# A change to a kernel

A Trainium2 kernel in raw Bass. Each change is traced through the code before it is run; then its result is given, and at the end why.

## The inputs

From the reference program:

~~~python
D_MODEL = 1024
BATCH = 1
SEQ = 256
DEPTH = 1
CHUNK = 64
N_MEM = 256
EPS = 1e-6
SB_HEADS = 8
SB_HEAD_DIM = 64
SB_WIDTH = SB_HEADS * SB_HEAD_DIM
SB_Q_BLOCK = 128
GDN_HEADS = 4
GDN_HEAD_DIM = 128
GDN_WIDTH = GDN_HEADS * GDN_HEAD_DIM
CONV_WIDTH = 4
X_HEADS = 4
X_HEAD_DIM = D_MODEL // X_HEADS
PEER_HEADS = 8
PEER_KEYS = 128
PEER_EXPERTS = PEER_KEYS * PEER_KEYS
PEER_TOPK = 16
PEER_QDIM = 256
PEER_TOKEN_BLOCK = 128
IN_SPLIT_SIZES = (SB_WIDTH, SB_WIDTH, SB_WIDTH, GDN_WIDTH, GDN_WIDTH, GDN_WIDTH, GDN_WIDTH,
                  GDN_HEADS, GDN_HEADS, D_MODEL, D_MODEL)
IN_COLS = 3 * SB_WIDTH + 4 * GDN_WIDTH + 2 * GDN_HEADS + 2 * D_MODEL
GLA_HEADS = 4
GLA_DK = 128
GLA_DV = 128
GLA_LOWRANK = 16
GLA_TAU = 16.0
GLA_QK = GLA_HEADS * GLA_DK
GLA_V = GLA_HEADS * GLA_DV
SGU_GROUPS = 4
SGU_GROUP_DIM = 128
SGU_BLOCK = 128
SGU_W = SGU_GROUPS * SGU_GROUP_DIM
PEER_DKEY = 256
PEER_NKEYS = 128
PEER_EXPERTS_2 = PEER_NKEYS * PEER_NKEYS
def setup_inputs(seed=0):
    out = dict(first_inputs(seed))
    for name, value in second_inputs(seed + 1).items():
        if name != "x":
            out[name + "_2"] = value
    return out
def setup_inputs(seed=0):
    import zlib
    import numpy as np
    out = dict(_drawn_inputs(seed))
    spreads = {}
    factors = {'g_cross': 3.327,
     'g_mem': 2.79,
     'gla_norm_g_2': 67.424,
     'sgu_ln_g_2': 154.462,
     'sgu_ln_b_2': 156.218,
     'sgu_b_2': 74.261,
     'g_peer': 3.065,
     'norm2_g_2': 21.175}
    for name, (base, spread) in spreads.items():
        noise = np.random.default_rng([zlib.crc32(name.encode()), seed]).standard_normal(out[name].shape)
        drawn = base * np.exp(spread * noise) if base else spread * noise
        out[name] = __import__('jax').numpy.asarray(drawn.astype(out[name].dtype))
    for name, factor in factors.items():
        out[name] = (out[name] * factor).astype(out[name].dtype)
    return out
~~~

## The kernel

This version passes the check below. Parts that the changes do not touch are left out, as marked.

~~~python
import numpy as np
import concourse.bass as bass
from concourse import mybir
from contextlib import ExitStack
F32 = mybir.dt.float32
F32R = mybir.dt.float32r
U32 = mybir.dt.uint32
ALU = mybir.AluOpType
ACT = mybir.ActivationFunctionType
AX = mybir.AxisListType
D = 1024
WR = 4
UR = 8
FD = 384
# ... lines 15 to 21 stand in the diff
EPS = 1e-6
NEG = -1e30
# ... lines 24 to 58 left out
    def up(self, *step):
        self.count += self.by
        self.values[step] = self.count
        return self.handle, self.by
    def at(self, *step):
        return self.handle, self.values.get(step, 1) if Signal.counting else self.values[step]
# ... lines 65 to 72 left out
    def take(self, use, *freed):
        n = self.n
        self.n += 1
        self.turn[use] = n
        self.freed.append(freed)
        old = self.freed[n - len(self.places)] if n >= len(self.places) else ()
        return self.place(use), [s.at(*step) for s, *step in old]
    def index(self, use):
        return (self.turn.get(use, 0) if Signal.counting else self.turn[use]) % len(self.places)
    def place(self, use):
        return self.places[self.index(use)]
# ... lines 84 to 86 left out
        beat = next(s, None)
# ... lines 88 to 91 left out
        beat = next(first[2], None)
# ... lines 93 to 97 left out
    def wait_ge(self, *a):
        return self
    def then_inc(self, *a):
        return self
# ... lines 102 to 105 left out
    max = max_index = match_replace = dma_start = indirect_dma_start = matmul
def P1(n):
# ... lines 108 to 127 stand in the diff
        with ExitStack() as early:
            se = lambda name: early.enter_context(nc.sbuf_tensor(name, [128, 2048], F32R))
# ... lines 130 to 134 left out
        BIG = sb("big_sb", [128, 32768])
# ... lines 136 to 139 left out
        NT = sb("nt_sb", [128, 4096])
# ... lines 141 to 153 left out
        GATE = sb("gate_sb", [128, 2, 128])
        H = sb("h_sb", [128, 128])
# ... lines 156 to 159 left out
        banks = [NP[:, 0:512], NP[:, 512:1024]] + [ctx.enter_context(nc.psum_tensor(f"bank{i}", [128, 512], F32)) for i in range(2, 8)]
        cm = lambda i: CST[:, i * 128:(i + 1) * 128]
# ... lines 162 to 167 stand in the diff
        hcol = lambda c, h: c[:, h:h + 1]
        f32 = lambda ap: ap.bitcast(F32)
# ... lines 170 to 172 left out
        def small(n, *name):
            if name not in columns:
                columns[name] = sum(c[1] for c in columns.values()), n
# ... lines 176 to 193 left out
        SQ = [r4(ROW[:, 0:512]), r4(R[:, 4096:4608])]
        SK = r4(R[:, 4608:5632])
# ... lines 196 to 208 left out
        GM = BIG[:, :].rearrange("p (b c t) -> p b c t", b=2, c=128)
# ... lines 210 to 219 left out
        GLU = {1: ACT.Gelu, 2: ACT.Gelu_apprx_tanh}
# ... lines 221 to 225 left out
        HB = [NT[:, o:o + 512].rearrange("p (c t) -> p c t", c=4) for o in (1024, 1536, 3072, 3584)]
# ... lines 227 to 235 left out
        (norm_a, norm_v, norm_g, norm_p, split_a, split_v, split_g, proj_p, proj_a, conv_v, conv_a, beta_a, beta_v,
         gdn_p, gdn_a, gdn_v, gdn_g, stick_p, stick_a, stick_v, mix_p, mix_v, mix_a, mem_a, mem_v, cross_p, cross_a, cross_v,
         row_p, row_a, sel_p, sel_a, sel_v, dot_v, dot_a, dot_g, dense_p, dense_a, dense_v, gate_p, gate_a, gate_v, val_p, val_a, val_v, low_v, fin_v,
# ... lines 239 to 248 left out
        ring_a, ring_b, ring_c, ring_m = Ring(banks[2:4]), Ring(banks[4:6]), Ring(banks[6:8]), Ring(banks[0:2])
# ... lines 250 to 264 left out
        def sync_program(e):
# ... lines 266 to 282 left out
            def weights():
# ... lines 284 to 286 left out
                def up(t, half_, beats):
                    for n in range(2):
                        yield beats[n]
                        chunk(("up", 1, t, half_, n), UP[1, half_] + n, (mix_p, "up", 1, t, half_, n))
# ... lines 291 to 344 left out
                def up(t, h, n):
                    chunk(("up", 2, t, h, n), UP[2, h] + n, (mix_p, "up", 2, t, h, n))
# ... lines 347 to 372 left out
            def rows():
# ... lines 374 to 376 left out
                yield T_VAL[1][0] + 10
                e.wait_ge(*gate_p.at("mm", 1, 0, 31))
# ... lines 379 to 387 left out
                e.wait_ge(*low_v.at("sum", 1))
# ... lines 389 to 392 left out
                yield T_VAL[2][0] + 10
                e.wait_ge(*gate_p.at("mm", 2, 0, 31))
                e.dma_start(ROW[0:1, :], a["rows"][R_FINAL2:R_FINAL2 + 1, :]).then_inc(*row_in.up("final", 2))
# ... lines 396 to 402 stand in the diff
                        e.wait_ge(*proj_p.at("gbt"))
                    else:
                        e.wait_ge(*sel_p.at("s", 1, (n - 2) // 8, (n - 2) % 8 // 2))
                    e.dma_start(SUB[:, n % 2, :], a["subk1"][h]).then_inc(*sub_in[n % 2].up(t, h))
            def dense(l):
                for c in range(128):
                    yield dense_beat(l, c - DR) + 0.2
                    if c == 0:
                        e.wait_ge(*proj_p.at("mm", ("mv", 3) if l == 1 else ("in2", 15)))
                    if c >= DR:
                        e.wait_ge(*dense_p.at("c", l, c - DR))
                    e.dma_start(UT[:, c % DR, :], a[f"ut{l}"][c]).then_inc(*ut_in[c % DR].up(l, c))
# ... lines 415 to 421 stand in the diff
                        e.wait_ge(*(dense_v.at("w", l, 31) if s < 4 else dense_p.at("c", l, 127)))
                    else:
# ... lines 424 to 426 left out
            def store():
                for t in range(2):
                    yield T_VAL[2][0] + T_VAL[2][1] * LAST[t] + 10
# ... lines 430 to 433 left out
            in_turn(first(), weights(), weights2(), rows(), subkeys(), dense(1), values(1), dense(2), values(2), store())
            for t in range(2):
                e.wait_ge(*out_in[t].at(1))
        def tensor_program(e):
            def take(ring, use, *done):
                bank, free = ring.take(use, *done)
                for f in free:
                    e.wait_ge(*f)
                return bank
# ... lines 443 to 452 left out
            def cols(use, beat):
                yield beat
                bk = take(ring_a, use, (proj_a, "ev", use))
# ... lines 456 to 462 left out
                i.then_inc(*proj_p.up("mm", use))
            def rows2(use, beat):
                yield beat
                bk = take(ring_a, use, (proj_a, "ev", use))
# ... lines 467 to 473 left out
                i.then_inc(*proj_p.up("mm", use))
# ... lines 475 to 480 left out
            def norm_x():
                yield 8
                e.wait_ge(*ident_in.at("all"))
                for t in range(2):
                    yield from transposed(ring_a, ("x",), t, XS[:, t, :], ((8, 9), (14, 15))[t], "xs", norm_v)
# ... lines 486 to 518 left out
            def gdn(t):
# ... lines 520 to 543 left out
                e.wait_ge(*gdn_v.at(t, "gm"))
# ... lines 545 to 658 left out
            def up(l, t, half_, src, beats, ready):
                for n in range(2):
                    use = ("up", l, t, half_, n)
                    w, landed = weight(use)
                    for c in range(4):
                        yield beats[n] + 0.85 * c
                        if c == 0:
                            bk = take(ring_a, use, (mix_v, "up", l, t, half_, n))
                            if n == 0:
                                for r in ready:
                                    e.wait_ge(*r)
                            e.wait_ge(*landed)
                        for k in range(4):
                            i = e.matmul(hs(bk, c), w[:, k * 512 + c * 128:k * 512 + (c + 1) * 128], src[:, k * 128:(k + 1) * 128],
                                         start=k == 0, stop=k == 3)
                    i.then_inc(*mix_p.up(*use))
# ... lines 675 to 688 left out
            def cross(t):
                s = s2 = LATER * t
                yield from transposed(ring_a, ("cross",), t, XB[t], (231.8 + s, 233.6 + s), "xs", norm_v)
                for n in range(2):
                    bk = None
                    for m in range(2):
                        for c in range(2):
                            yield 235.6 + s + 6.8 * n + 3.4 * m + 1.7 * c
                            use = ("cq", 1, t, 2 * n + m)
                            if m == 0 and c == 0:
                                bk = take(ring_a, ("cq", t, n), (cross_a, "q", t, n))
# ... lines 700 to 707 left out
                for n in range(2):
                    yield 251.8 + s + 1.9 * n
                    bk = take(ring_a, ("score", t, n), (cross_a, "exp", t, 2 * n + 1))
# ... lines 711 to 717 left out
                for n in range(2):
                    yield 266.1 + s2 + 1.8 * n
                    bk = take(ring_a, ("pt", t, n), (cross_a, "pt", t, n))
# ... lines 721 to 724 left out
                for n in range(2):
                    yield 269.4 + s2 + 2.3 * n
                    bk = take(ring_a, ("o", t, n), (cross_a, "o", t, n))
# ... lines 728 to 736 left out
            def mixer1(t):
                if t == 0:
                    yield from up(1, 0, 0, OSB[0], (169.4, 172.8), [stick_a.at("out", 0, 1)])
                    yield from up(1, 0, 1, OG[0], (176.2, 179.6), [gdn_v.at(0, "og")])
                    yield from square(("sq", 1), 0, 213, mix_v.at("mg", 1, 0, 1))
                else:
                    yield from up(1, 1, 0, OSB[1], (290, 293.4), [stick_a.at("out", 1, 1)])
                    yield from up(1, 1, 1, OG[1], (297, 300.4), [gdn_v.at(1, "og")])
                    yield from square(("sq", 1), 1, 304, mix_v.at("mg", 1, 1, 1))
                yield from cross(t)
            def mixer2(t):
                s = 46 * t
                yield from up(2, t, 0, Y2[t][:, 0:512], (1201 + s, 1204.4 + s), [gla_v.at(t, "ya")])
                yield from up(2, t, 1, Y2[t][:, 512:1024], (1208 + s, 1211.5 + s), [sgu_v.at(t, "yb")])
                yield from square(("sq", 2), t, 1217 + s, mix_v.at("mg", 2, t, 1))
            def peer_norm(l, t):
# ... lines 753 to 762 stand in the diff
                    if h == 0:
                        e.wait_ge(*norm_a.at("tab", "peer", l, t, 1))
                    w, landed = weight(use)
                    e.wait_ge(*landed)
                    for c in range(2):
                        for k in range(8):
# ... lines 769 to 777 stand in the diff
                        sp = h % 2 if l == 1 else 0
                        if l == 1:
                            e.wait_ge(*sub_in[sp].at(t, h))
                        elif t == 0 and h == 0:
                            e.wait_ge(*subk2_in.at("all"))
                        for c in range(2):
# ... lines 784 to 790 stand in the diff
                    i = e.transpose(hs(bk, w), EF[:, t, w, :], ident)
                i.then_inc(*gate_p.up("et", l, t))
            def dense(l):
                for c in range(128):
                    yield dense_beat(l, c)
                    if c % 4 == 0:
                        bk = take(ring_b, ("h", l, c // 4), (dense_a, "h", l, c // 4))
                        if c == 0:
                            e.wait_ge(*norm_a.at("tab", "peer", l, 1, 1))
                    e.wait_ge(*ut_in[c % DR].at(l, c))
                    for k in range(8):
                        i = e.matmul(hs(bk, c % 4), UT[:, c % DR, k * 128:(k + 1) * 128], TN[1][:, k, :], start=k == 0, stop=k == 7)
                    i.then_inc(*dense_p.up("c", l, c))
            def gates(l, t):
                T, dt = T_GATE[l, t]
                ab = gate_places(t)
                yield T - 2
                bk = take(ring_c, ("at", l, t), (gate_a, "at", l, t))
                if t:
                    e.wait_ge(*sel_v.at("gf", l, 1, 3))
                else:
                    e.wait_ge(*dot_v.at("mu", l, 7))
                e.transpose(bk[:, 0:128], GATE[:, 1, :] if t else H[:, :], ident).then_inc(*gate_p.up("at", l, t))
# ... lines 814 to 820 stand in the diff
                    i.then_inc(*gate_p.up("mm", l, t, j))
            def values(l):
                for s, (c, ts) in enumerate(STEPS):
# ... lines 824 to 826 left out
                    if s == 0:
                        yield T_VAL[l][0]
                        for x in range(2):
                            take(ring_b, ("sums", l, x), (fin_v, "fin", l, 1, 1))
                    for part, (x, y) in enumerate(((gh, VH), (gl, VH), (gh, VL))):
                        yield T_VAL[l][0] + T_VAL[l][1] * s + 0.6 * part
# ... lines 833 to 850 left out
            def keys():
                bks = [None] * 4
                for t in range(2):
                    for n in range(4):
                        yield ((1051.5, 1055, 1073, 1076.4), (1084, 1087.4, 1090.8, 1094.2))[t][n]
                        if t == 0:
                            bks[n] = take(ring_a if n < 2 else ring_b, ("kv", n), (kv_a, n, 1))
# ... lines 858 to 869 left out
            def proj2():
                yield 1098
                bk = take(ring_a, ("alr",), (proj_a, "alr"))
# ... lines 873 to 939 left out
        def scalar_program(e):
            def act(out, in_, func, scale=1.0, bias=0.0, **kw):
                return e.activation(out, in_, func, bias=bias, scale=scale, **kw)
            def copy(out, in_, scale=1.0):
                return act(out, in_, ACT.Copy, scale)
# ... lines 945 to 997 left out
            def proj():
                for n in range(22):
# ... lines 1000 to 1002 left out
                    e.wait_ge(*proj_p.at("mm", use))
# ... lines 1004 to 1030 left out
            def betas():
                yield 30
                e.wait_ge(*proj_p.at("gb"))
                copy(SUB[0:8, 1, :], ring_a.place(("gb",))[0:8, 0:256]).then_inc(*proj_a.up("gb0"))
                yield 33
                e.wait_ge(*proj_p.at("gbt"))
                copy(gb, ring_a.place(("gb",))[:, 256:272]).then_inc(*proj_a.up("gb"))
# ... lines 1038 to 1048 left out
            def memory_hi():
                yield 173.3
                e.wait_ge(*proj_p.at("mm", ("in", 21)))
# ... lines 1052 to 1054 left out
            def memory():
                for use, b in [(("mk", n), 190 + 5.7 * n) for n in range(3)] + [(("mv", n), 206 + 7 * n) for n in range(2)] + [
# ... lines 1057 to 1059 left out
                    e.wait_ge(*proj_p.at("mm", use))
# ... lines 1061 to 1175 left out
            def mixer1(t):
# ... lines 1177 to 1184 left out
                for n in range(2):
# ... lines 1186 to 1189 left out
                    copy(half(XB[t], n), ring_a.place(("cq", t, n))[:, :]).then_inc(*cross_a.up("q", t, n))
                for h in range(4):
# ... lines 1192 to 1196 left out
                    act(PP[t][:, h, :], ring_a.place(("score", t, n))[:, j * 256:(j + 1) * 256], ACT.Exp, 1.0 / 16, small(4, "mx", t)[:, h:h + 1],
                        accum_out=small(4, "sum", t)[:, h:h + 1]).then_inc(*cross_a.up("exp", t, h))
                for n in range(2):
                    yield 266.8 + s2 + 1.8 * n
                    e.wait_ge(*cross_p.at("pt", t, n))
                    copy(PT[t][:, 4 * n:4 * n + 4, :], r4(ring_a.place(("pt", t, n))[:, :])).then_inc(*cross_a.up("pt", t, n))
                for n in range(2):
                    yield 271.4 + s2 + 2 * n
                    e.wait_ge(*cross_p.at("o", t, n))
                    copy(half(TA, n), ring_a.place(("o", t, n))[:, :]).then_inc(*cross_a.up("o", t, n))
            def peer_norm(l, t):
                b = {(1, 0): 282, (1, 1): 282 + LATER, (2, 0): 1225, (2, 1): 1271}[l, t]
                yield from squares(("peer", l, t), X[:, t, :], (b, b + 6.8), x_added(mix_v, *(("co", 1) if l == 1 else ("sq", 2)), t))
                for h in range(2):
                    yield b + 10.8 + 0.8 * h
                    e.wait_ge(*norm_p.at("peer", l, t, h))
                    if l == 2 and t == 0:
                        e.wait_ge(*mix_p.at("up", 2, 0, 1, 1))
                    copy(TN[t][:, 4 * h:4 * h + 4, :], r4(ring_a.place(("peer", l, t, h))[:, :])).then_inc(*norm_a.up("tab", "peer", l, t, h))
                if t == 0:
                    yield b + 13
                    for h in range(2):
# ... lines 1219 to 1227 stand in the diff
                    elif l == 2:
# ... lines 1229 to 1237 stand in the diff
                        act(GATE[:, t, j * 32 + h * 16:j * 32 + (h + 1) * 16], F[:, 192 + 16 * h:208 + 16 * h], ACT.Exp,
                            bias=F[:, 224 + h:225 + h], accum_out=F[:, 226 + h:227 + h]).then_inc(*sel_a.up("ge", l, t, j, h))
            def experts(l):
                T, dt = T_DOT[l]
                for k in range(128):
                    yield T + dt * k + 3
                    g = UB[k % UR]
                    if pooled(k):
                        e.wait_ge(*dot_g.at("dot", l, k))
                        act(g, g, ACT.Copy, accum_out=H[:, k:k + 1]).then_inc(*dot_a.up("dot", l, k))
                    if k % 16 == 15:
                        hb = H[:, k - 15:k + 1]
                        e.wait_ge(*dot_v.at("dot", l, k - 1 if pooled(k) else k))
# ... lines 1251 to 1269 stand in the diff
                yield T - 1.7
                e.wait_ge(*gate_p.at("et", l, t))
                copy(EF[:, t, :, :], c2(ring_c.place(("et", l, t))[:, 0:256])).then_inc(*gate_a.up("et", l, t))
                yield T - 1.5
# ... lines 1274 to 1286 stand in the diff
                    e.wait_ge(*gate_v.at("eq", l, t, j))
                    for n in range(4):
# ... lines 1289 to 1297 stand in the diff
                    b, n = s % 2, len(ts)
                    yield T_VAL[l][0] + T_VAL[l][1] * s - (5 if s < 3 else 2)
# ... lines 1300 to 1303 left out
                    elif s == 0:
                        e.wait_ge(*dense_p.at("c", l, 127))
                    copy(VH[:, b, :], VSL[vslot(s)]).then_inc(*val_a.up("vh", l, s))
                    yield T_VAL[l][0] + T_VAL[l][1] * s - (1 if s else 0.5)
                    if s == 0:
                        e.wait_ge(*dense_v.at("w", l, 31))
                        e.wait_ge(*gate_v.at("eq", l, 0, 31))
                    if s > 1:
                        e.wait_ge(*val_p.at("p2", l, s - 2))
                    gs = GM[:, ts[0]:ts[-1] + 1, c, :]
                    copy(GH[:, b, 0:n * 128].rearrange("p (a t) -> p a t", a=n), gs).then_inc(*val_a.up("gh", l, s))
            def final(l, t):
                b = T_VAL[l][0] + T_VAL[l][1] * LAST[t] + 4.5
                yield from squares(("fin", l, t), X[:, t, :], (b, b + 0.4), [([] if t else [low_v.at("sum", l)]) + [fin_v.at("fin", l, t, 0)], [fin_v.at("fin", l, t, 1)]])
# ... lines 1318 to 1322 left out
            def keys():
                for t in range(2):
                    for n in range(4):
                        yield ((1055, 1058.5, 1076.5, 1080), (1087.5, 1091, 1094.3, 1097.7))[t][n]
                        dst = (K2 if n < 2 else V2)[t][:, n % 2 * 256:n % 2 * 256 + 256]
                        bk = (ring_a if n < 2 else ring_b).place(("kv", n))
                        e.wait_ge(*kv_p.at("kv", n, t))
                        copy(dst, bk[:, t * 256:(t + 1) * 256]).then_inc(*kv_a.up(n, t))
            def proj2():
# ... lines 1332 to 1334 left out
                copy(ALR[0:16, :], ring_a.place(("alr",))[0:16, 0:256]).then_inc(*proj_a.up("alr"))
                for n in range(16):
                    use = ("in2", n)
                    yield 1107 + 5 * n if n < 2 else 1123 + 6.6 * (n - 2) if n < 8 else 1164 + 5.4 * (n - 8)
                    bk = ring_a.place(use)
                    e.wait_ge(*proj_p.at("mm", use))
                    for t in range(2):
                        if n < 2:
                            i = act(SV2[t][:, n * 256:(n + 1) * 256], bk[:, t * 256:(t + 1) * 256], ACT.Gelu_apprx_tanh)
                        elif n < 8:
# ... lines 1345 to 1399 left out
        def vector_program(e):
            def tt(out, x, y, op):
                return e.tensor_tensor(out, x, y, op)
# ... lines 1403 to 1421 left out
            def gained(step, dst, ring, gain, beats):
                for h in range(2):
# ... lines 1424 to 1426 left out
                    tt(dst[:, 4 * h:4 * h + 4, :], r4(ring.place((*step, h))[:, :]), g, ALU.mult).then_inc(*norm_v.up("tab", *step, h))
# ... lines 1428 to 1509 left out
            def gdn(t):
# ... lines 1511 to 1537 left out
                i.then_inc(*gdn_v.up(t, "gm"))
                yield at(77)
                e.wait_ge(*gdn_a.at(t, "e1"))
                tt(r4(s1), r4(s1), cm4(C_L), ALU.mult).then_inc(*gdn_v.up(t, "e1"))
                yield at(77.6)
                e.wait_ge(*gdn_a.at(t, "e2"))
                tt(r4(s5), r4(s5), cm4(C_UI), ALU.mult).then_inc(*gdn_v.up(t, "e2"))
# ... lines 1545 to 1557 left out
                tt(r4(s2), r4(s1), cm4(C_M1), ALU.mult).then_inc(*gdn_v.up(t, "t0"))
                yield at(84.9)
                e.wait_ge(*gdn_v.at(t, "t0"))
                stt(r4(s2), r4(s2), -1.0, cm4(C_ID), ALU.mult, ALU.add).then_inc(*gdn_v.up(t, "to", 0))
                yield at(85.5)
                e.wait_ge(*gdn_a.at(t, "ev"))
                tt(r4(s4), r4(bank("at")[:, :]), cm4(C_M1T), ALU.mult).then_inc(*gdn_v.up(t, "x0"))
                yield at(86.3)
                e.wait_ge(*gdn_v.at(t, "x0"))
                stt(r4(s4), r4(s4), -1.0, cm4(C_ID), ALU.mult, ALU.add).then_inc(*gdn_v.up(t, "xo", 0))
                for lv in range(1, 7):
# ... lines 1569 to 1571 left out
                    tt(r4(s0), r4(bank("p", lv)[:, :]), cm4(C_M1 + lv), ALU.mult).then_inc(*gdn_v.up(t, "po", lv))
# ... lines 1573 to 1607 left out
            def stick(t):
                ring = ring_c
                for grp in range(2):
                    for kb in range(t, -1, -1):
                        s, z = SPB[t][kb], ZC[t][kb]
                        if kb == t:
# ... lines 1614 to 1620 left out
                            tt(r4(z), r4(ring.place(("stick", t, "s", grp, kb))[:, :]), cm4(C_NEG), ALU.add).then_inc(*stick_v.up("z", t, grp, kb))
# ... lines 1622 to 1628 left out
            def up(l, t, half_, gates_, beats):
                for n in range(2):
                    yield beats[n]
                    use = ("up", l, t, half_, n)
                    gslice = half(gates_, n)
                    bk = ring_a.place(use)
                    e.wait_ge(*mix_p.at(*use))
                    if half_ == 0:
                        if n == 0:
                            e.wait_ge(*(mix_a.at("sg", t) if l == 1 else proj_a.at("ev", ("in2", 15))))
                        tt(half(TA, n), bk[:, :], gslice, ALU.mult).then_inc(*mix_v.up("up", l, t, 0, n))
                    else:
                        tt(gslice, bk[:, :], gslice, ALU.mult).then_inc(*mix_v.up("up", l, t, 1, n))
                        e.wait_ge(*mix_v.now())
                        tt(half(TA, n), half(TA, n), gslice, ALU.add).then_inc(*mix_v.up("mg", l, t, n))
            def square(key, t, beats):
                for n in range(2):
                    yield beats[n]
                    e.wait_ge(*mix_p.at(*key, t, 2 * n + 1))
                    tt(half(X[:, t, :], n), half(X[:, t, :], n), ring_a.place((*key, t, "out", n))[:, :], ALU.add).then_inc(*mix_v.up(*key, t, n))
            def mixer1(t):
# ... lines 1650 to 1655 left out
                yield from gained(("cross", t), ta3, ring_a, V_GCROSS, (232.3 + s, 235 + s))
                mx, sm, rc = small(4, "mx", t), small(4, "sum", t), small(4, "rc", t)
                for n in range(2):
# ... lines 1659 to 1661 left out
                    e.tensor_reduce(m, ring_a.place(("score", t, n))[:, :].rearrange("p (a b) -> p a b", a=2), axis=AX.X, op=ALU.max).then_inc(
# ... lines 1663 to 1672 left out
            def mixer2(t):
                s = 46 * t
                yield from up(2, t, 0, GA2[t][0], (1205 + s, 1209 + s))
                yield from up(2, t, 1, GA2[t][1], (1212 + s, 1216 + s))
                yield from square(("sq", 2), t, (1224.3 + s, 1231.7 + s))
# ... lines 1678 to 1685 left out
            def peer_norm(l, t):
                b = {(1, 0): 288.6, (1, 1): 288.6 + LATER, (2, 0): 1232, (2, 1): 1278}[l, t]
                yield from mean(("peer", l, t), (b, b + 0.8))
                yield from weighted("peer", l, t, N[:, t, :], (b + 2.4, b + 3))
            def final(l, t):
                b = T_VAL[l][0] + T_VAL[l][1] * LAST[t] + 5
# ... lines 1692 to 1704 stand in the diff
                    BV, nb, sm, rc, e8 = F[:, 192:224], F[:, 224:226], F[:, 226:228], F[:, 228:230], abf[:, 32:64]
                    first, rest = [lambda x, v, o=o: x[:, 16 * v + o:16 * v + o + 8] for o in (0, 8)]
                    ef = EF[:, t, :, j * 32:(j + 1) * 32]
                    SS = ring_c.place(("s", l, t, j))
                    at = lambda *s: sel_v.at(*s, l, t, j)
                    up_ = lambda *s: sel_v.up(*s, l, t, j)
# ... lines 1711 to 1722 left out
                    i.then_inc(*sel_v.up("x1", l, t, j))
# ... lines 1724 to 1756 left out
                    ts(nb, BV.rearrange("p (h k) -> p h k", h=2)[:, :, 0], -1.0, ALU.mult).then_inc(*sel_v.up("nb", l, t, j))
# ... lines 1758 to 1781 left out
                    if t == 0:
                        yield beat(43)
                        e.wait_ge(*at("er"))
                        stt(IDX[:, j * 32:(j + 1) * 32], ef[:, 0, :], 128.0, ef[:, 1, :], ALU.mult, ALU.add).then_inc(*sel_v.up("ix", l, 0, j))
                    yield beat(45)
                    gt = GATE[:, t, j * 32:(j + 1) * 32].rearrange("p (h k) -> p h k", h=2)
# ... lines 1788 to 1790 left out
                    tt(gt, gt, rc.unsqueeze(2).broadcast_to([128, 2, 16]), ALU.mult).then_inc(*sel_v.up("gf", l, t, j))
            def experts(l):
                T, dt = T_DOT[l]
                for k in range(128):
                    g = UB[k % UR]
                    yield T + dt * k
                    if not pooled(k):
                        if k == 0:
                            e.wait_ge(*norm_a.at("np", l, 1))
                        e.wait_ge(*u_in[k % UR].at(l, k))
                        e.tensor_tensor_reduce(g, g, NP[:, :], 1.0, 0.0, ALU.mult, ALU.add, H[:, k:k + 1]).then_inc(*dot_v.up("dot", l, k))
                    if k % 16 == 15:
                        yield T + dt * k + 6
                        hb = H[:, k - 15:k + 1]
                        e.wait_ge(*dot_a.at("act", l, k // 16))
                        e.wait_ge(*sel_v.at("gf", l, 0, k // 32))
                        tt(hb, hb, GATE[:, 0, k - 15:k + 1], ALU.mult).then_inc(*dot_v.up("mu", l, k // 16))
            def gates(l, t):
# ... lines 1809 to 1821 stand in the diff
                    if j == 0:
                        e.wait_ge(*gate_a.at("et", l, t))
                    if j >= len(ab):
                        e.wait_ge(*gate_p.at("mm", l, t, j - len(ab)))
                    elif j == 0:
                        e.wait_ge(*(gate_p.at("mm", l, 1, 31) if t == 0 else proj_p.at("mm", ("mv", 3) if l == 1 else ("in2", 15))))
                    tt(place.rearrange("p (w j c) -> p w j c", w=2, j=4), io.unsqueeze(1).unsqueeze(1).broadcast_to([128, 2, 4, 128]),
                       EF[:, t, :, 4 * j:4 * j + 4].unsqueeze(3).broadcast_to([128, 2, 4, 128]), ALU.is_equal).then_inc(*gate_v.up("eq", l, t, j))
                    if t and j > 2:
                        yield T + dt * j + 0.5
# ... lines 1832 to 1848 stand in the diff
                    dst = X[:, 0, 0:FD] if n % 2 == 0 else LSUM
                    if n == 1:
                        e.wait_ge(*sel_p.at("s", l, 1, 3))
                    if n > 1:
                        e.wait_ge(*low_v.at(l, n - 2))
                    e.wait_ge(*low_in[n % 3].at(l, n))
                    if n == 1:
                        ts(dst, LSL[n % 3], H[:, n:n + 1], ALU.mult).then_inc(*low_v.up(l, n))
                    else:
                        stt(dst, LSL[n % 3], H[:, n:n + 1], dst, ALU.mult, ALU.add).then_inc(*low_v.up(l, n))
                yield low_beat(l, 128) + 6
                e.wait_ge(*low_v.now())
                tt(X[:, 0, 0:FD], X[:, 0, 0:FD], LSUM, ALU.add).then_inc(*low_v.up("sum", l))
            def values(l):
                for s, (c, ts_) in enumerate(STEPS):
                    b, n = s % 2, len(ts_)
                    yield T_VAL[l][0] + T_VAL[l][1] * s - 0.4
                    gs = GM[:, ts_[0]:ts_[-1] + 1, c, :]
# ... lines 1867 to 1869 left out
                    yield T_VAL[l][0] + T_VAL[l][1] * s
                    tt(VL[:, b, :], VSL[vslot(s)], f32(VH[:, b, :]), ALU.subtract).then_inc(*val_v.up("vl", l, s))
            def sums_out(l, t):
                for m, (n0, n1) in enumerate(MM[t]):
                    yield T_VAL[l][0] + T_VAL[l][1] * LAST[t] + 3.2 + 0.5 * m
# ... lines 1875 to 1877 left out
            def norm_2():
# ... lines 1879 to 1883 left out
                tt(r4(SWT), r4(SWT), cm4(C_SG), ALU.mult).then_inc(*sgu_v.up("mask"))
# ... lines 1885 to 1890 left out
            def gla(t):
# ... lines 1892 to 1894 left out
                dec, ss, f = small(8, "dec", t), small(4, "gss", t), small(4, "gf", t)
# ... lines 1896 to 1931 left out
                tt(r4(RT[t]), r4(RT[t]), vec(V_GLA, 4).unsqueeze(2).broadcast_to([128, 4, 128]), ALU.mult).then_inc(*gla_v.up(t, "rg"))
# ... lines 1933 to 1936 left out
            def sgu(t):
# ... lines 1938 to 1945 left out
                e.tensor_reduce(sm, SV2[t], axis=AX.X, op=ALU.add).then_inc(*sgu_v.up(t, "sum"))
# ... lines 1947 to 1964 left out
                else:
                    e.wait_ge(*gla_v.at(1, "kd"))
                tt(Y2[t][:, 512:1024], ring_c.place(("sgu", t))[:, :], SUT[t], ALU.mult).then_inc(*sgu_v.up(t, "yb"))
            in_turn(norm_x(), splits(), norm_mem(), conv(), betas(), gdn(0), stick(0), mixer1(0), memory_lo(), stick(1), gdn(1), peer_norm(1, 0),
                    experts(1), select(1, 0), mixer1(1), peer_norm(1, 1), select(1, 1), gates(1, 1), dense(1), gates(1, 0), lows(1),
                    values(1), sums_out(1, 0), sums_out(1, 1), final(1, 0), final(1, 1), norm_2(), gla(0), sgu(0), gla(1), sgu(1),
                    mixer2(0), mixer2(1), peer_norm(2, 0), experts(2), select(2, 0), peer_norm(2, 1), select(2, 1), gates(2, 1), dense(2), gates(2, 0),
                    lows(2), values(2), sums_out(2, 0), sums_out(2, 1), final(2, 0), final(2, 1))
        def gpsimd_program(e):
            def root(out, x, n):
                return e.tensor_tensor(out, x, vec(V_MHALF) if n == 1 else vec(V_MHALF).broadcast_to([128, n]), ALU.pow)
# ... lines 1976 to 2014 left out
            def rows(l):
                T, dt = T_GATHER[l]
                for k in range(128):
                    yield T + dt * k
                    if k % 32 == 0:
                        e.wait_ge(*sel_v.at("ix", l, 0, k // 32))
                    if k == 0:
                        e.wait_ge(*proj_p.at("mm", ("mv", 3) if l == 1 else ("in2", 15)))
                    if k >= UR:
                        e.wait_ge(*(dot_a if pooled(k - UR) else dot_v).at("dot", l, k - UR))
                    gather(UB[k % UR], a[f"u{l}"], k).then_inc(*u_in[k % UR].up(l, k))
            def dots(l):
                T, dt = T_GATHER[l]
                for k in range(1, 128, POOLDOT):
                    yield T + dt * (k + 6) + 0.9
# ... lines 2030 to 2033 left out
            def lows(l):
                for n in range(128):
                    yield low_beat(l, n)
                    if n == 0:
                        e.wait_ge(*dot_v.at("mu", l, 7))
                    if n >= 3:
                        e.wait_ge(*low_v.at(l, n - 3))
                    gather(LSL[n % 3], a[f"vl{l}"], n).then_inc(*low_in[n % 3].up(l, n))
            def gla(t):
                yield 1141.4 + 50 * t
                e.wait_ge(*gla_v.at(t, "f"))
                root(small(4, "gf", t), small(4, "gf", t), 4).then_inc(*gla_g.up(t))
# ... lines 2046 to 2138 left out
~~~

## The check

Each version is built for the chip and then run in the instruction-level simulator with its race detector on. The run must end, and the outputs must be finite and agree with the reference within bounds. A version can fail by a data race, a semaphore race, a deadlock, NaN or inf, wrong values, a read of memory that it has not written, or a refusal by the build. The simulator fills memory that was never written with NaN and refuses most reads of bytes that still belong to an earlier tile.

## Change 1, to the kernel above

~~~diff
--- before.py
+++ after.py
@@ -15,7 +15,6 @@
 VD = D - FD
 DR = 4
 TAIL = 8
-BEFORE = 60
 POOLDOT = 3
 P_NORM2, P_STICK1, P_GDN1 = -1, 6, 4
 P_TILE1 = ((0, 0), (1, 0))
@@ -108,20 +107,27 @@
     return 20 + 6.8 * n
 def gdn_beat(t, x):
     return x if t == 0 else 160 + (x - 65) * 1.25
-T_SEL = {(1, 0): 298, (1, 1): 438, (2, 0): 1239, (2, 1): 1380}
+T_SEL = {(1, 0): (298, 34), (1, 1): (432, 23), (2, 0): (1239, 34), (2, 1): (1374, 23)}
 T_GATHER = {1: (328, 1.9), 2: (1268, 2.0)}
 T_DOT = {1: (336, 1.9), 2: (1276, 2.0)}
-T_DENSE = {1: 396, 2: 1290}
-T_GATE = {(1, 0): (650, 2.0), (1, 1): (580, 2.0), (2, 0): (1595, 2.0), (2, 1): (1525, 2.0)}
+T_DENSE = {1: (396, 1.95), 2: (1290, 1.98)}
+T_GATE = {(1, 0): (598, 1.7), (1, 1): (540, 1.7), (2, 0): (1545, 1.7), (2, 1): (1484, 1.7)}
 T_VAL = {1: (768, 2.1), 2: (1713, 2.4)}
-T_LOW = {1: (615, 2.3), 2: (1560, 2.3)}
-LOWS = 42
+T_LOW = {1: (600, 2.3), 2: (1547, 2.3)}
+LOWS = 24
 LATER = 91
 def dense_beat(l, c):
-    g = T_GATE[l, 1][0]
-    return T_DENSE[l] + (g - T_DENSE[l]) / BEFORE * c if c < BEFORE else g + 2 + 2.7 * (c - BEFORE) if c < BEFORE + 24 else g + 68 + 1.8 * (c - BEFORE - 24)
+    return T_DENSE[l][0] + T_DENSE[l][1] * c
+def dense_act(l, n):
+    return dense_beat(l, 4 * n + 3) + 1
+def gate_out(l, t, j):
+    return T_GATE[l, t][0] + T_GATE[l, t][1] * (j + 1) + 1.4
+def groups_before(l, j):
+    return sum(dense_act(l, n) < gate_out(l, 1, j) for n in range(32))
+def gates_before(l, n):
+    return sum(gate_out(l, 1, j) < dense_act(l, n) for j in range(32))
 def low_beat(l, n):
-    return T_LOW[l][0] + T_LOW[l][1] * n if n < LOWS else T_VAL[l][0] + T_VAL[l][1] * 1.1 * (n - LOWS)
+    return T_LOW[l][0] + T_LOW[l][1] * n if n < LOWS else T_VAL[l][0] + T_VAL[l][1] * (n - LOWS)
 def build(nc, a):
     with ExitStack() as ctx:
         sb = lambda name, shape, dt=F32: ctx.enter_context(nc.sbuf_tensor(name, shape, dt))
@@ -162,6 +168,7 @@
         cm4 = lambda i: cm(i).unsqueeze(1).broadcast_to([128, 4, 128])
         vec = lambda i, n=1: VEC[:, i:i + n]
         r4 = lambda ap: ap.rearrange("p (a b) -> p a b", a=4)
+        by_chunk = lambda ap: ap.rearrange("p (n c) -> p c n", n=4)
         c2 = lambda ap: ap.rearrange("p (c t) -> p c t", c=2)
         k8 = lambda ap: ap.rearrange("p (k t) -> p k t", k=8)
         hs = lambda ap, h: ap[:, h * 128:(h + 1) * 128]
@@ -396,7 +403,7 @@
             def subkeys():
                 for n in range(16):
                     t, h = n // 8, n % 8
-                    yield 120 if n < 2 else T_SEL[1, t] + 34 * (h // 2 - 1) + 6 if h > 1 else 400 + 15 * h
+                    yield 120 if n < 2 else T_SEL[1, t][0] + T_SEL[1, t][1] * (h // 2 - 1) + 6 if h > 1 else 400 + 15 * h
                     if n == 0:
                         e.wait_ge(*split_v.at("wsm", 1))
                     elif n == 1:
@@ -415,7 +422,7 @@
             def values(l):
                 table = a[f"v{l}"]
                 for s, (c, ts) in enumerate(STEPS):
-                    yield dense_beat(l, 120 if s < 2 else 128) + 0.1 * s if s < 5 else T_VAL[l][0] + T_VAL[l][1] * (s - 4)
+                    yield max(dense_beat(l, 125), gate_out(l, 0, 30)) + s if s < 5 else T_VAL[l][0] + T_VAL[l][1] * (s - 4)
                     if s < 2:
                         e.wait_ge(*gate_p.at("mm", l, 0, 31))
                     elif s < 5:
@@ -753,10 +760,10 @@
                 b = {(1, 0): 292, (1, 1): 292 + LATER, (2, 0): 1234, (2, 1): 1280}[l, t]
                 yield from transposed(ring_a, ("peer", l), t, N[:, t, :], (b, b + 1), "n3", norm_a)
             def queries(l, t):
-                T = T_SEL[l, t]
+                T, dj = T_SEL[l, t]
                 for h in range(8):
                     j = h // 2
-                    yield (T - 4 if j == 0 else T + 34 * j - 24) + 4 * (h % 2)
+                    yield (T - 4 if j == 0 else T + dj * (j - 0.7)) + 4 * (h % 2)
                     use = ("q", l, t, h)
                     if h % 2 == 0:
                         bk = take(ring_c, ("q", l, t, j), (sel_a, "qt", l, t, j))
@@ -769,9 +776,9 @@
                             i = e.matmul(hs(bk, 2 * (h % 2) + c), w[:, k * 256 + c * 128:k * 256 + (c + 1) * 128], TN[t][:, k, :], start=k == 0, stop=k == 7)
                     i.then_inc(*sel_p.up(*use))
             def scores(l, t):
-                T = T_SEL[l, t]
+                T, dj = T_SEL[l, t]
                 for j in range(4):
-                    yield T + 5 if j == 0 else T + 34 * j - 4
+                    yield T + 5 if j == 0 else T + dj * j - 4
                     bk = take(ring_c, ("s", l, t, j), (sel_v, "x1", l, t, j))
                     e.wait_ge(*sel_a.at("qt", l, t, j))
                     for h in (2 * j, 2 * j + 1):
@@ -784,7 +791,7 @@
                             i = e.matmul(hs(bk, 2 * c + h % 2), hs(SW, 2 * (h % 2) + c), SUB[:, sp, c * 128:(c + 1) * 128], start=True, stop=True)
                     i.then_inc(*sel_p.up("s", l, t, j))
             def experts(l, t):
-                yield T_SEL[l, t] + 142 if t else T_GATE[l, t][0] - 6
+                yield T_GATE[l, 1][0] - 5 if t else T_GATE[l, t][0] - 6
                 bk = take(ring_c, ("et", l, t), (gate_a, "et", l, t))
                 e.wait_ge(*sel_v.at("er", l, t, 3))
                 for w in range(2):
@@ -814,7 +821,7 @@
                 for j in range(32):
                     yield T + dt * j + 2
                     place = ab[j % len(ab)]
-                    bk = take(ring_a, ("gm", l, t, j), (gate_v if t else gate_a, "gm", l, t, j))
+                    bk = take(ring_a, ("gm", l, t, j), (gate_v if t and groups_before(l, j) else gate_a, "gm", l, t, j))
                     e.wait_ge(*gate_a.at("sc", l, t, j))
                     for n in range(4):
                         i = e.matmul(hs(bk, n), hs(place, n), hs(place, 4 + n), start=True, stop=True)
@@ -1219,9 +1226,9 @@
                         e.wait_ge(*norm_v.at("n3", "peer", l, 0, h))
                         copy(half(NP, h), half(N[:, 0, :], h)).then_inc(*norm_a.up("np", l, h))
             def queries(l, t):
-                T = T_SEL[l, t]
+                T, dj = T_SEL[l, t]
                 for j in range(4):
-                    yield T + 4 if j == 0 else T + 34 * j - 5
+                    yield T + 4 if j == 0 else T + dj * j - 5
                     e.wait_ge(*sel_p.at("q", l, t, 2 * j + 1))
                     if j or t:
                         e.wait_ge(*sel_p.at("s", l, *((t, j - 1) if j else (0, 3))))
@@ -1229,9 +1236,9 @@
                         e.wait_ge(*sgu_p.at(1))
                     copy(SW[:, 0:512], ring_c.place(("q", l, t, j))[:, :]).then_inc(*sel_a.up("qt", l, t, j))
             def softmax(l, t):
-                T = T_SEL[l, t]
+                T, dj = T_SEL[l, t]
                 for j in range(4):
-                    yield T + 34 * j + 23
+                    yield T + dj * j + 23
                     F = SV[:, j % 2, :]
                     e.wait_ge(*sel_v.at("nb", l, t, j))
                     for h in range(2):
@@ -1251,19 +1258,22 @@
                         e.wait_ge(*dot_a.now())
                         act(hb, hb, GLU[l]).then_inc(*dot_a.up("act", l, k // 16))
             def dense(l):
+                spare = 0
                 for n in range(32):
-                    late = 4 * n - BEFORE
-                    yield max(dense_beat(l, 4 * n + 3) + 1, T_GATE[l, 1][0] + 66 if late >= 16 else 0)
+                    done = 4 * gates_before(l, n)
+                    yield dense_act(l, n)
                     e.wait_ge(*dense_p.at("c", l, 4 * n + 3))
                     bk = r4(ring_b.place(("h", l, n))[:, :])
-                    if late < 0:
-                        act(GM[:, 1, 4 * n:4 * n + 4, :], bk, GLU[l]).then_inc(*dense_a.up("h", l, n))
-                    else:
-                        if late >= 16:
+                    if done:
+                        if spare >= 4:
                             e.wait_ge(*dense_v.at("w", l, n - 4))
-                        elif late == 8:
+                        elif spare == 2:
                             e.wait_ge(*sel_p.at("q", l, 0, 7))
-                        act(HB[late // 4 % 4], bk, GLU[l]).then_inc(*dense_a.up("h", l, n))
+                        i = act(HB[n % 4][:, :, 0:done], bk[:, :, 0:done], GLU[l])
+                        spare += 1
+                    if done < 128:
+                        i = act(GM[:, 1, 4 * n:4 * n + 4, done:128], bk[:, :, done:128], GLU[l])
+                    i.then_inc(*dense_a.up("h", l, n))
             def gates(l, t):
                 T, dt = T_GATE[l, t]
                 ab = gate_places(t)
@@ -1274,13 +1284,13 @@
                 e.wait_ge(*gate_p.at("at", l, t))
                 copy(GATE[:, t, :], ring_c.place(("at", l, t))[:, 0:128]).then_inc(*gate_a.up("at", l, t))
                 e.wait_ge(*gate_a.now())
-                gm = GM[:, t, :, :].rearrange("p c t -> p t c")
-                first_ = BEFORE if t else 0
                 def place_out(j):
+                    first_ = 4 * groups_before(l, j) if t else 0
                     if j == 0:
                         e.wait_ge(*sel_p.at("q", l, 1, 7))
-                    e.wait_ge(*gate_p.at("mm", l, t, j))
-                    copy(gm[:, 4 * j:4 * j + 4, first_:128], r4(ring_a.place(("gm", l, t, j))[:, :])[:, :, first_:128]).then_inc(*gate_a.up("gm", l, t, j))
+                    if first_ < 128:
+                        e.wait_ge(*gate_p.at("mm", l, t, j))
+                        copy(GM[:, t, first_:128, 4 * j:4 * j + 4], by_chunk(ring_a.place(("gm", l, t, j))[:, :])[:, first_:128, :]).then_inc(*gate_a.up("gm", l, t, j))
                 for j in range(32):
                     yield T + dt * j + 1
                     place = ab[j % len(ab)]
@@ -1289,9 +1299,9 @@
                         i = copy(hs(place, n), hs(place, n), GATE[:, t, 4 * j + n:4 * j + n + 1])
                     i.then_inc(*gate_a.up("sc", l, t, j))
                     if j:
-                        yield T + dt * j + 1.4
+                        yield gate_out(l, t, j - 1)
                         place_out(j - 1)
-                yield T + dt * 32 + 0.8
+                yield gate_out(l, t, 31)
                 place_out(31)
             def values(l):
                 for s, (c, ts) in enumerate(STEPS):
@@ -1692,13 +1702,13 @@
                 yield from mean(("fin", l, t), (b, b + 0.8))
                 yield from weighted("fin", l, t, X[:, t, :], (b + 2.4, b + 3))
             def select(l, t):
-                T = T_SEL[l, t]
+                T, dj = T_SEL[l, t]
                 S2 = SW[:, 512:1024]
                 CD, CD2 = [SW[:, 1024 + 272 * i:1296 + 272 * i].rearrange("p (h c) -> p h c", h=2) for i in range(2)]
                 OH = SW[:, 1568:2080].bitcast(mybir.dt.bfloat16).rearrange("p (v k a) -> p v k a", v=4, a=16)
                 ii, pos, row_, low3 = SU[:, 0:64], SU[:, 64:96], SU[:, 96:128], SU[:, 128:160]
                 for j in range(4):
-                    beat = lambda n: T + 34 * j + 6.5 + 0.5 * n
+                    beat = lambda n: T + dj * j + 6.5 + 0.5 * n
                     F = SV[:, j % 2, :]
                     vv, iif, abf = F[:, 0:64], F[:, 64:128], F[:, 128:192]
                     v4 = vv.rearrange("p (c h a) -> p c h a", c=2, h=2)
@@ -1809,13 +1819,13 @@
                 T, dt = T_GATE[l, t]
                 ab = gate_places(t)
                 io = cm(C_IOTA)
-                gm = GM[:, 1, :, :].rearrange("p c t -> p t c")
                 def weigh(j):
-                    if j == 0:
-                        e.wait_ge(*dense_a.at("h", l, BEFORE // 4 - 1))
-                    e.wait_ge(*gate_a.at("gm", l, 1, j))
-                    x = gm[:, 4 * j:4 * j + 4, 0:BEFORE]
-                    tt(x, r4(ring_a.place(("gm", l, 1, j))[:, :])[:, :, 0:BEFORE], x, ALU.mult).then_inc(*gate_v.up("gm", l, 1, j))
+                    done = groups_before(l, j)
+                    if done:
+                        e.wait_ge(*dense_a.at("h", l, done - 1))
+                        e.wait_ge(*(gate_a.at("gm", l, 1, j) if done < 32 else gate_p.at("mm", l, 1, j)))
+                        x = GM[:, 1, 0:4 * done, 4 * j:4 * j + 4]
+                        tt(x, by_chunk(ring_a.place(("gm", l, 1, j))[:, :])[:, 0:4 * done, :], x, ALU.mult).then_inc(*gate_v.up("gm", l, 1, j))
                 for j in range(32):
                     yield T + dt * j
                     place = ab[j % len(ab)]
@@ -1832,17 +1842,17 @@
                         weigh(j - 3)
                 if t:
                     for j in range(29, 32):
-                        yield T + dt * 31 + (1, 1.8, 2.9)[j - 29]
+                        yield T + dt * (j + 3) + 0.5
                         weigh(j)
             def dense(l):
-                for n in range(BEFORE // 4, 32):
-                    late = 4 * n - BEFORE
-                    yield max(dense_beat(l, 4 * n + 3) + 1.8, T_GATE[l, 1][0] + 65.5)
-                    if late == 0:
-                        e.wait_ge(*gate_a.at("gm", l, 1, 31))
-                    e.wait_ge(*dense_a.at("h", l, n))
-                    x = GM[:, 1, 4 * n:4 * n + 4, :]
-                    tt(x, x, HB[late // 4 % 4], ALU.mult).then_inc(*dense_v.up("w", l, n))
+                for n in range(32):
+                    done = gates_before(l, n)
+                    yield dense_act(l, n) + 2.5
+                    if done:
+                        e.wait_ge(*gate_a.at("gm", l, 1, done - 1))
+                        e.wait_ge(*dense_a.at("h", l, n))
+                        x = GM[:, 1, 4 * n:4 * n + 4, 0:4 * done]
+                        tt(x, x, HB[n % 4][:, :, 0:4 * done], ALU.mult).then_inc(*dense_v.up("w", l, n))
             def lows(l):
                 for n in range(128):
                     yield low_beat(l, n) + 6
~~~

### Trace

1. The diff in order.
- `BEFORE` is removed. `T_SEL`, `T_DENSE` and `T_GATE` get new times, `LOWS` becomes 24, and `dense_act`, `gate_out`, `groups_before` and `gates_before` are added.
- `by_chunk` is a new view of a 512-column bank.
- The sync beats of subkeys and values change.
- The tensor beats of queries, scores and experts change, and `take(ring_a, ("gm",...))` picks its freeing signal by `groups_before`.
- Scalar queries and softmax beats change. Scalar `dense` splits each group between `HB[n % 4]` and `GM[:, 1]`, and `place_out` starts at chunk `first_`.
- Vector `select` beats change. `weigh` covers `0:4*done` chunks, and `dense` covers tokens `0:4*done` for every n with `done`.

2. Is every (chunk group n, token group j) pair multiplied exactly once? For l=1, `dense_act` = 402.85+7.8n and `gate_out` = 543.1+1.7j. `groups_before(0)` = 18 (n=17 gives 535.45, n=18 gives 543.25) and `groups_before(31)` = 25. `gates_before` is 0 at n=17, 1 at n=18, 28 at n=24 and 32 at n=25. A tie needs 7.8n-1.7j = 140.25, impossible in tenths. For l=2, `dense_act` = 1296.94+7.92n and `gate_out` = 1487.1+1.7j. A tie needs 396n-85j = 9508, whose only n in range is 18, with j=-28. The two strict comparisons are therefore complements. For l=2, `groups_before` runs 25 to 31, `gates_before(25)` = 5 and `gates_before(31)` = 32.

3. Pair (18, 0): `place_out(0)` copies `GM[:, 1, 72:128, 0:4]`. Act n=18 then writes `HB[2][:, :, 0:4]` and `GM[:, 1, 72:76, 4:128]`, so the gate survives. Vector `dense` waits `gate_a ("gm",1,1,0)` and `dense_a ("h",1,18)`, then multiplies. Pair (17, 0): act n=17 wrote all its tokens in GM, `weigh(0)` waits `("h",1,17)` and `gate_a ("gm",1,1,0)`, then multiplies chunks 0:72. At j=31, `weigh` takes chunks 0:100 and `place_out` takes 100:128. Each product reads bytes already written and awaited.

4. Shapes: `by_chunk` turns bank column n*128+c into [128, 128, 4]; sliced `[:, first_:128, :]` it matches `GM[:, t, first_:128, 4j:4j+4]`. `HB[...][:, :, 0:done]` and `bk[:, :, 0:done]` are both [128, 4, done], at most 128 wide. Scalar and vector may read PSUM, and all outputs are SBUF fp32.

5. PSUM: can scalar and vector touch one ring_a bank together? The Trainium skill's PSUM page makes even two reads in one bank and quadrant collide. `weigh` waits `gate_a ("gm",l,1,j)` whenever `done < 32`, and done is at most 25 or 31. The bank is released by `gate_v ("gm")`, since `groups_before` is never 0, and that increment exists. For t=0 the reader is scalar alone, with `gate_a`. Closed.

6. HB reuse: the first spare is n=18 for l=1, landing in `HB[2]`; the old first went to `HB[0]`, and the `sel_p ("q",l,0,7)` wait stood at the first use of `HB[2]`. Now the wait comes at `spare == 2`, which is n=20, `HB[0]`. Is `HB[2]` written over a live `TN[0]`? Scalar `queries(1,0)` at j=3 already waits `sel_p ("q",1,0,7)` at beat 298+102-5 = 395, and act n=18 comes at 543.25 on the same queue. For l=2 that wait is at 1336, before n=25 at 1494.94. The order holds.

7. HB rewrite: n=22 has spare 4 and waits `("w",1,18)`, the same slot; n=21 is the first use of `HB[1]`. For l=2, n=29 waits 25. Each such `w` exists because `done` is nonzero from the first spare onward.

8. Cycle test. Tensor mm j at T+1.7j+2 waits `weigh(j-2)` at T+1.7j+2.2. That needs `place_out(j-2)` at T+1.7j-0.3 and a dense act that scalar issued earlier. Vector `dense` n sits at dense_beat+3.5, behind any `weigh` that tensor needed before chunk 4n+3. Act n waits `w` n-4, about 29 beats older. At the seam, eq(1,0,0) at 598 precedes `weigh(31)` at 598.3; it needs mm(1,1,31) at 594.7, which needs `weigh(29)` at 594.9. No cycle.

9. Selection at 23 beats per j. Tensor takes ring_c at T-4 (q0), T+5 (s0), T+6.9 (q1), T+19 (s1), T+29.9 (q2), T+42 (s2), still alternating. Select's last beat is +29 and the next j starts at +29.5. Scalar `qt` j+1 waits the scores of j before overwriting SW. For l=1 the last `gf` is at 530, `et` at 535 and `at` at 538; for l=2 they are 1472, 1479 and 1482. Subkey h=7 loads at 484 after waiting s(1,1,2) at 474. These agree.

10. Table t=0: `at` on tensor at 596 waits `dot_v ("mu",1,7)`, vector beat 583.3. For l=2 it is 1543 against 1536. Values loads at 652.1+s follow the last UT load near 636, and their waits are retained. Scalar values s=0 waits `eq` l 0 31 (650.7), issued after `weigh(31)`, and `("w",l,31)`, covering every GM[1] product.

11. Low sum: the new beat is 768+2.1*104+6 = 992.4, formerly about 973. `final(l,0)` must follow it. `LAST` is left out, while `keys()` at 1051.5 suggests a later final. No printed cycle appears.

12. GM[1] before q weights are finished: does direct writing reach bytes formerly protected by `place_out`'s `sel_p ("q",l,1,7)` wait? Tensor q7 for l=2 is at 1430.9 and chunk 71 at 1430.58, so n up to 17 (chunks 0:72) can land first; before the change it was n up to 10. For l=1 the figures are chunks 0:48 against 0:40. The q weight slots inside BIG, and the beats that load them, are left out. This conflict is neither shown nor excluded, and the same holds for a weight load issued behind a UT load.

13. Forecast: the printed split is exact and every new read is awaited. The riskiest access is the half-group product in vector `dense`, closed by `gate_a.at("gm", l, 1, done - 1)` together with `dense_a.at("h", l, n)`. The remaining doubt is the hidden placement and load beats of the query weights in step 12, a race or a hang if wrong. A pass is the likelier outcome.

Verdict before the run: it passes the check (chance of passing: 71 in 100).

### Result

The version failed with a data race.

~~~text
RaceCondition: Single-core race (core 0)
READ(big_sb) without proper synchronization with prior op WRITE(big_sb) which is Activation instruction #671, but this READ is only synchronized with Activation instructions through #670.
Prior Instruction I-4870 : ACT Activation wait:S[gate_p]>=67 out=[dt.float32@big_sb_set+120:[[32768, 128], [128, 128], [1, 4]]] in=[dt.float32@bank3_set:[[512, 128], [1, 128], [128, 4]], 0, 1, 0] func=ActivationFunctionType.Copy  update:S[gate_a]++1
Current Instruction I-4878 : ACT Activation wait:S[gate_v]>=96 out=[dt.float32r@g_hi_set:[[512, 128], [1, 256]]] in=[dt.float32@big_sb_set+8192:[[32768, 128], [16384, 2], [1, 128]], 0, 1, 0] func=ActivationFunctionType.Copy  update:S[val_a]++1
~~~

## Trying a fix

The WRITE, #671, is `place_out(30)` for l=1, t=0: offset 120 is token 4*30, and `gate_p` 67 is 34 for t=1, two transposes and 31 products. The READ is the s=0 `gs` copy of chunk 64 (8192/128), both token tiles. Its `gate_v` 96 counts 64 `eq` and 32 `weigh`; neither `eq` nor `mm` 31 needs `place_out(30)` or `place_out(31)`. Before, `("w", 1, 31)` covered them: activation n=31 at 728 followed the last `place_out` at 714.8. The new `T_DENSE` and `T_GATE` put that activation at 644.65, ahead of `place_out` at 652.1 and 653.8. Step 10 checked only `GM[:, 1]`. The copy must wait for `gate_a` of t=0, j=31, at the first read; later copies follow it. l=2 has the same slip (1543.46 against 1599.1), mended by the same line.

~~~diff
--- before.py
+++ after.py
@@ -1319,4 +1319,5 @@
                         e.wait_ge(*dense_v.at("w", l, 31))
                         e.wait_ge(*gate_v.at("eq", l, 0, 31))
+                        e.wait_ge(*gate_a.at("gm", l, 0, 31))
                     if s > 1:
                         e.wait_ge(*val_p.at("p2", l, s - 2))
~~~

The count of `("gm", l, 0, 31)` is reached only after every t=0 `place_out`, so both unawaited writes are closed in both layers. Those increments stand earlier on the scalar queue, 653.8 before 767.5 and 1600.8 before 1712.5, so the wait adds no cycle. No space or count changes. What remains is layer 2, likely unreached by this run, chiefly the query weights of step 12, and the late low sum of step 11. Chance of passing: 72 in 100.

The patched version passed the check.

The pass confirms the added wait and settles the forecast's layer 2 and step 11 doubts for the simulator only; the patched version was not run on a chip. Two numbers of the cause are off: "activation n=31 at 728" is 726.4, and "1543.46" is 1542.46. Neither changes an order. The patch cures the fault with a needed order, keeps the whole change, and shows no other place to mend.

## Why change 1 failed

The rule comes from the message: a ScalarE read of bytes that ScalarE wrote needs a semaphore chain or an explicit drain, queue order alone not being accepted. The Trainium skill's VectorE page likewise has a same-engine read after write need a semaphore, with a stale ScalarE accumulator case. The old cover was indirect, through `dense_a` and then `w`. Harm on a chip is unclear: that page's measured cases vanish with one intervening VectorE op, and a `VH` copy lies between here.

The trace in hindsight. Step 10 went wrong. It closed on "covering every GM[1] product" and never asked who orders the `GM[0]` half, although `gs = GM[:, ts[0]:ts[-1] + 1, c, :]` can span both. The t=0 gate copies and the `GH` copy share the scalar queue, and their order was left unchecked. Step 13 carried the miss on: it named the half-group product as the riskiest access and left doubt only over the hidden query weights, while this printed read had no semaphore chain from the last two gate copies.

The printed code showed it: `eq` 31 waits for an earlier `gate_p` product, and setting `dense_act(1, 31)` beside `gate_out(1, 0, 31)` shows the old cover gone. In layer 2, 1542.46 lies before `T_GATE[2, 0]` = 1545, so `w` 31 covers no t=0 gate copy. In both layers the wait for `mm` 31 in `place_out(31)` still covers the copies up to `place_out(29)`, so the same two are left open.

The exact split of steps 2 and 3 is not contradicted. Step 12's doubt over weight slots was not what the message named; the patched version keeps those beats and passes, which says nothing of a chip.

To carry over. When new beats move instructions within an engine's queue, recompute for each wait which earlier instructions its semaphore chain still implies. Include same-engine producers that were covered only because a later instruction's increment stood behind them.
